# A change to a kernel

A Trainium2 kernel in raw Bass. Each change is traced through the code before it is run; then its result is given, and at the end why.

## The inputs

From the reference program:

~~~python
D_MODEL = 1024
BATCH = 1
SEQ = 256
DEPTH = 2
HEAD_DIM = 64
ATTN_SCALE = HEAD_DIM ** -0.5
SWA_HEADS = D_MODEL // 128
SWA_KV_HEADS = SWA_HEADS // 4
SWA_GROUP = SWA_HEADS // SWA_KV_HEADS
SWA_WINDOW = 128
SWA_BLOCK = 128
SC_WIDTH = D_MODEL // 2
SC_KSIZE = 3
MOBA_HEADS = D_MODEL // 128
MOBA_BLOCK = 256
MOBA_TOPK = 3
MOBA_QCHUNK = 32
N_ALIBI_HEADS = SWA_HEADS + MOBA_HEADS
FFN_HIDDEN = -(-8 * D_MODEL // (3 * 256)) * 256
ALPHA = (2 * DEPTH) ** 0.25
BETA = (8 * DEPTH) ** -0.25
LN_EPS = 1e-5
A_Q = SWA_HEADS * HEAD_DIM
A_KV = SWA_KV_HEADS * HEAD_DIM
C_QKV = MOBA_HEADS * HEAD_DIM
PROJ_SIZES = (A_Q, A_KV, A_KV,
              SC_WIDTH, SC_WIDTH, SC_WIDTH,
              C_QKV, C_QKV, C_QKV,
              D_MODEL, D_MODEL, D_MODEL)
PROJ_SPLITS = tuple(int(s) for s in np.cumsum(PROJ_SIZES)[:-1])
PROJ_WIDTH = int(sum(PROJ_SIZES))
GRID_W = 64
CTX_LEN = 256
N_MIXERS = 2
N_A_LAYERS = (DEPTH + 1) // 2
N_B_LAYERS = DEPTH // 2
CHUNK = 64
def setup_inputs(seed=0):
    out = dict(first_inputs(seed))
    for name, value in second_inputs(seed + 1).items():
        if name != "x":
            out[name + "_2"] = value
    return out
def setup_inputs(seed=0):
    import zlib
    import numpy as np
    out = dict(_drawn_inputs(seed))
    spreads = {}
    factors = {'attn_sinks': 8.0,
     'norm_mix_g_2': 5.526,
     'norm_ffn_g_2': 5.124,
     'final_norm_g_2': 2.714,
     'mlstm_conv_b_2': 8.0,
     'mlstm_igate_b_2': 8.0,
     'mlstm_head_norm_g_2': 8.0,
     'ret_group_norm_g_2': 8.0}
    for name, (base, spread) in spreads.items():
        noise = np.random.default_rng([zlib.crc32(name.encode()), seed]).standard_normal(out[name].shape)
        drawn = base * np.exp(spread * noise) if base else spread * noise
        out[name] = jnp.asarray(drawn.astype(out[name].dtype))
    for name, factor in factors.items():
        out[name] = (out[name] * factor).astype(out[name].dtype)
    return out
~~~

## The kernel

This version passes the check below. Parts that the changes do not touch are left out, as marked.

~~~python
import concourse.bass as bass
from concourse import mybir
from contextlib import ExitStack
F32 = mybir.dt.float32
U32 = mybir.dt.uint32
ALU = mybir.AluOpType
ACT = mybir.ActivationFunctionType
X_AXIS = mybir.AxisListType.X
P = 128
D = 1024
KT = D // P
SEQ = 256
TT = SEQ // P
# ... lines 14 to 19 left out
SCALE = HD ** -0.5
# ... lines 21 to 26 left out
EXPERTS = 16
# ... lines 28 to 35 left out
class BankPlan:
    REL, EV, TICK, HOLD = "rel", "ev", "tick", "hold"
# ... lines 38 to 41 left out
    def plan(self, stage, entries, times=1):
# ... lines 43 to 76 left out
    def full(self, stage, key, i=0):
        _, v, per, _, _ = self.units[stage, key]
        return i * per + v
    def free(self, stage, key, i=0):
        _, _, _, u, per = self.units[stage, key]
        return i * per + (u + 1)
    def emptied(self, stage, key, i=0):
# ... lines 84 to 105 left out
    banks = (("A", (5, 6)), ("B", (3, 7)), ("C", (1, 2)), ("D", (4,)))
    return [banks[i] for i in (2, 0, 1, 3)] if q in RUNS else banks
STREAMS = 2
CTX, LAT = 0, 1
DV = D // HEADS
CONV_TAPS = 5
GROUPS = EXPERTS // 4
SPLIT = D // 4
# ... lines 114 to 122 left out
           5: [("o", 1, 0)], 6: [("o", 1, 1)], 7: [("o", 1, 2)]}
BEHIND0 = [("o", 1, 3)]
BESIDE1 = {0: [("kv", 6)], 1: [("kv", 7)], 2: [("g", 0, 2)], 4: [("g", 0, 3)], 6: [("g", 1, 2)],
# ... lines 126 to 131 stand in the diff
        if t != tiles[0]:
            steps += [("rT", t - 1, 0), ("rT", t - 1, 1)]
        steps += [("wo", 0, t)] + [R] * (t == last) + [("wo", 1, t)] + [R] * (t == last)
# ... lines 135 to 141 left out
    banks = (("A", (5, 6)), ("B", (3, 7)), ("C", (1, 2)), ("D", (4,)))
    return [banks[n] for n in (2, 0, 1, 3)] if i == 0 else banks
def plan_second(banks):
    R = BankPlan.REL
    hT = [("hT", s, m) for s in (CTX, LAT) for m in range(4)]
    mix0 = list(hT)
# ... lines 148 to 150 left out
    mix0 += [("v", 0, t) for t in range(4)] + [R] + BEFORE0 + [("rbb",), ("aT",)]
    for h in range(HEADS + 1):
        if h < HEADS:
            mix0 += [("s", h, 0), ("s", h, 1), ("s", h, 2)]
        for key in BESIDE0.get(h, ()):
            mix0 += [key] + [R] * (key[2] == 3)
        if h:
            mix0 += [("h", h - 1, i) for i in range(4)]
    mix0 += BEHIND0 + [R] + [("yT", k) for k in range(KT)]
    mix0 += out_steps(range(4))
    banks.plan("mix0", mix0)
# ... lines 162 to 170 stand in the diff
        if h < HEADS:
            mix1 += [("s", h, 0), ("s", h, 1)]
        for key in BESIDE1.get(h, ()):
            mix1 += half_panel("kv", key[1]) if key[0] == "kv" else [key] + [R] * (key[2] == 3)
# ... lines 175 to 179 left out
    banks.release[banks.stage_panels["mix1"][0] + 4] = (banks.full("mix1", ("o", HEADS - 1)), 0, 0)
    plan_moe(banks, 1)
def expert_steps():
    steps = []
    for g in range(GROUPS):
# ... lines 185 to 187 left out
        steps += [("x", g + 1)] * (g + 1 < GROUPS) + [("y", a + 3)]
    return steps + [("c", GROUPS - 1)]
def besides(layer, kind, e):
    return (kind, e) == ("u", 1) or (layer, kind, e) == (1, "g", 1)
def plan_moe(banks, layer):
    R, EV = BankPlan.REL, BankPlan.EV
    src = streams_of(layer)
# ... lines 195 to 197 left out
    order = []
    for kind, e in expert_steps():
        if kind in "guy" and besides(layer, kind, e):
            order += [BankPlan.TICK, (kind, e)]
        elif kind in "guy":
            order += [EV, (kind, e), R]
        elif kind == "i":
            order += [("it",)] + [("idx", s) for s in src]
        elif kind == "r":
            order += [("rep",)]
# ... lines 208 to 214 stand in the diff
        return ctx.enter_context(nc.sbuf_tensor(name, shape, dt))
    def sem(name):
        return ctx.enter_context(nc.semaphore(name))
    ring, arena, ht, x, c, lnp, const, st = (S[n] for n in ("ring", "arena", "ht", "x", "c", "lnp", "const", "st"))
# ... lines 219 to 221 left out
    psum, pe_done, panel_in = S["psum"], S["pe_done"], S["panel_in"]
    one_col, rep_mat = const[:, 774:775], const[0:32, 776:904]
    router = view(S["par_both"][:, :], DEPTH, P)
    rtc, rt_bias = sb("rtc", [P, 3, KT, 32]), sb("rt_bias", [P, DEPTH, STREAMS, EXPERTS])
    rt_coef, rt_diag = sb("rt_coef", [P, 3, KT]), sb("rt_diag", [EXPERTS, DEPTH, STREAMS, EXPERTS])
    coef = view(st[:, 146:210], 4, STREAMS, KT)
    ss, rs = st[:, 0:4], st[:, 4:8]
    mods_ffn, gain_ffn = S["mods_ffn"], S["gain_ffn"]
    hT = view(ht[:, :], KT, 2 * SEQ)
    tokens = [c[:, 0, :], c[:, 1, :], x[:, 0, :], x[:, 1, :]]
    lflat = lnp[:, :, :].rearrange("p a b -> p (a b)")
    gb_moe = view(S["spare"][:, :], STREAMS, D)
# ... lines 234 to 239 left out
    xh0 = view(arena[:, 8224:12320], 4, D)
# ... lines 241 to 248 left out
    o_late = view(gb_moe[:, :, :].rearrange("p a b -> p (a b)"), 4, HALF)
# ... lines 250 to 260 left out
    y_four = view(arena[:, 2048:4096], STREAMS, D)
# ... lines 262 to 266 left out
    pick = view(ht[:, 0:2048], STREAMS, TT, GROUPS, P)
    spread_back = view(ht[:, 2048:4096], STREAMS, GROUPS, SEQ)
# ... lines 269 to 281 left out
    sel_m = view(arena[:, s0 + 992:s0 + 1024], STREAMS, GROUPS, 4)
    sel = view(arena[:, s0 + 200:s0 + 216], 2, STREAMS, GROUPS)
    qT, kT = view(arena[:, 0:2048], HEADS, SEQ), view(arena[:, 2048:6144], HEADS, 2 * SEQ)
    rv, rg = view(arena[:, 6144:10240], 4, D), view(arena[:, 10240:12288], TT, D)
    xh1 = view(arena[:, 12288:16384], 4, D)
# ... lines 287 to 308 left out
    names = ("gain_loaded", "wg_loaded", "gbias_clear", "gbias_loaded", "router_loaded", "ret_loaded",
             "decay_loaded", "gain_free", "squares_ready", "ms_ready", "rms_ready", "xh_ready", "conv_ready", "silu_ready",
             "wg_ready", "abs_ready", "softplus_ready", "rows_ready", "mdiag_ready", "exp_w_ready", "w_ready",
             "yt_ready", "head_ss_ready", "head_ms_ready", "head_rms_ready", "og_ready", "diag_ready", "streams_ready",
             "shift_ready", "aff_exp_ready", "aff_ready", "block_ready", "back_ready",
# ... lines 314 to 320 stand in the diff
    rows_saved, rows_in = sem("rows_saved"), [sem(f"rows_in_{b}") for b in range(2)]
    side_in = [sem(f"side_in_{h}") for h in range(2)]
    side_g_in = [sem(f"side_g_in_{h}") for h in range(2)]
    def sync(sp, load_panel):
        n = [banks.stage_panels["mix0"][0]]
        def halves(src):
            v = src.rearrange("(h k p) n -> h p k n", h=2, p=P)
            return [(slice(4 * h, 4 * h + 4), v[h]) for h in range(2)]
# ... lines 329 to 331 left out
        def experts(layer):
# ... lines 333 to 335 left out
            def beside_gate(ks):
                rows = w["g"][1].rearrange("(p j) n -> p j n", p=P)
                for k in ks:
                    sp.dma_start(side_g[k], rows[:, k, :]).then_inc(side_g_in[k // 4], 16)
            for kind, e in rest[:3] + [("u", 1)] + rest[3:]:
                rows = w[kind][e].rearrange("(p j) n -> p j n", p=P)
                if besides(layer, kind, e):
                    sp.wait_ge(pe_done, banks.full(f"mix{layer}", ("lgT",)))
                    for h in range(2):
                        r = 4 // len(side[h])
                        for i, part in enumerate(side[h]):
                            sp.dma_start(part, rows[:, 4 * h + r * i:4 * h + r * i + r, :]).then_inc(side_in[h], 8 * r)
# ... lines 348 to 350 left out
                if (layer, kind, e) == (1, "y", 0):
                    sp.wait_ge(pe_done, banks.full("mix1", ("yT", 3)))
                    beside_gate(range(7))
                for h in range(2):
# ... lines 355 to 357 left out
                    sp.dma_start(view(ring[:, slot, :], PANEL // D, D), rows[:, 4 * h:4 * h + 4, :]
# ... lines 359 to 372 left out
        for t, ready in ((0, Q["first_row_ready"]), (1, Q["final_ready"])):
            sp.wait_ge(ready, 1)
            sp.dma_start(out[0, P * t:P * t + P, :], x[:, t, :]).then_inc(S["out_stored"], 16)
    def gpsimd(pool):
        for l in range(DEPTH):
            pool.dma_start(view(router[:, l, :], KT, EXPERTS),
# ... lines 379 to 391 left out
        for h in range(HEADS):
            if h == 1:
                pool.wait_ge(pe_done, banks.full("mix0", ("aT",)))
# ... lines 395 to 397 left out
        pool.wait_ge(pe_done, banks.full("mix0", ("o", 1, 3)))
        for s in (CTX, LAT):
            pool.dma_start(gb[:, s, :], mods_rows[0, 1 - s:2 - s, 0:D].to_broadcast([P, D])).then_inc(gb_in, 16)
        pool.wait_ge(Q["gain_free"], 1)
        pool.dma_start(lnp[:, 0, :], I["ret_group_norm_g_2"].to_broadcast([P, D])).then_inc(Q["gain_loaded"], 16)
        pool.dma_start(logg, I["ret_decay_logit_2"].rearrange("a b h -> a (b h)").to_broadcast([P, 16])
                       ).then_inc(Q["decay_loaded"], 16)
        pool.wait_ge(pe_done, banks.full("mix1", ("hT", LAT, 3)))
        pool.dma_start(arena[:, 12288:14848], K["ret"]).then_inc(Q["ret_loaded"], 16)
        pool.dma_start(arena[:, 14848:15360], K["rope"]).then_inc(Q["ret_loaded"], 16)
        pool.wait_ge(pe_done, banks.full("mix1", ("g", 1, 3)))
        pool.dma_start(gb[:, LAT, :], mods_rows[1, 0:1, 0:D].to_broadcast([P, D])).then_inc(gb_in, 16)
        pool.wait_ge(pe_done, banks.full("exp1", ("g", 1)))
        pool.dma_start(c[:, 0, :], I["final_norm_g_2"].rearrange("(a d) -> a d", a=1).to_broadcast([P, D])
                       ).then_inc(Q["gain_loaded"], 16)
# ... lines 413 to 427 stand in the diff
            a = SEQ * (c == 3)
            right = made_right[c][:, k, :] if c in made_right else hT[:, 4 * (c in (2, 3)) + k, a:a + SEQ]
            return left, right
# ... lines 431 to 436 left out
        def gate_rows_bcast(stage, src, first):
            for m, (s, n) in enumerate((s, n) for s in src for n in range(2)):
                bank = open_bank(pe, stage, ("gbc", s, n))
                pe.wait_ge(Q["diag_ready"], first + m + 1)
                diag = gate_diag_of(stage)
# ... lines 442 to 448 stand in the diff
                slot = panel(0, HALF)
            for name, two in unit_banks(i):
                bank = open_bank(pe, "mix0", ("qk", i, name))
                for j, c in enumerate(two):
                    if part == 0 and c in (5, 6, 3, 7):
                        pe.wait_ge(Q["qk_sums_ready"], 4 * n + {5: 1, 6: 2, 3: 3, 7: 4}[c])
# ... lines 455 to 462 left out
        bank = open_bank(pe, "mix0", ("gr",))
        pe.wait_ge(Q["wg_ready"], 1)
        for k in range(KT):
            last = mm(bank, wg[:, k, :], hT[:, k, :], start=k == 0, stop=k == KT - 1)
        last.then_inc(pe_done, 1)
        bank = open_bank(pe, "mix0", ("rb",))
        pe.wait_ge(Q["router_loaded"], 32)
        pe.wait_ge(Q["rtc_ready"], 1)
        for l in range(DEPTH):
            for k in range(KT):
                last = mm(bank[0:EXPERTS, 2 * l:2 * l + 2], view(router[:, l, :], KT, EXPERTS)[:, k, :],
                          mods[l][:, 24 + k, :], start=l == 0 and k == 0, stop=l == DEPTH - 1 and k == KT - 1)
        last.then_inc(pe_done, 1)
        project("mix0", [(t, ("v", 0, t)) for t in range(4)], panel(0, HALF), hT)
# ... lines 477 to 497 left out
        def beside(stage, keys):
            for key in keys:
# ... lines 500 to 504 left out
                project(stage, [(key[2], key)], state["beside"], hT)
        beside("mix0", BEFORE0)
        wait_emptied(pe, "mix0", ("rb",))
        bank = open_bank(pe, "mix0", ("rbb",))
        mm(bank[:, 0:64], one_col[0:EXPERTS, :].to_broadcast([EXPERTS, P]), rt_diag[:, :, :, :].rearrange("p a b c -> p (a b c)"),
           start=True, stop=True).then_inc(pe_done, 1)
        pe.wait_ge(Q["rows_ready"], 1)
        bank = open_bank(pe, "mix0", ("aT",))
        for m, rows in enumerate((gate_rows, b_rows)):
            for t in range(4):
                last = nc.tensor.transpose(bank[:, 256 * m + 64 * t:256 * m + 64 * t + 64], rows[0:64, P * t:P * t + P],
# ... lines 516 to 603 left out
        def moe(layer):
            src = streams_of(layer)
            tiles = (0, 1, 2, 3) if layer == 0 else (2, 3)
            stage = f"moe{layer}"
            rows = 32 * len(tiles)
            wait_emptied(pe, f"mix{layer}", ("lgT",))
            bank = open_bank(pe, stage, ("lg",))
            nc.tensor.transpose(bank[:, 0:rows], logit_T[0:rows, :], ident[0:rows, 0:rows]).then_inc(pe_done, 1)
# ... lines 612 to 636 left out
            def up(kind, e):
                bank = open_bank(pe, stage, (kind, e))
                for k in range(KT):
# ... lines 640 to 658 left out
                    for m in range(n):
                        for j in range(4):
                            last = mm(bank[32 * j:32 * j + 32, SPLIT * m:SPLIT * m + SPLIT],
                                      (x_last if layer else x_four)[:, k, e % 4, SLOTS * m:SLOTS * m + SLOTS],
                                      row[:, SPLIT * j:SPLIT * j + SPLIT],
# ... lines 664 to 666 left out
            def down(e):
                pe.wait_ge(Q["hid_ready"], EXPERTS * layer + e + 1)
                bank = open_bank(pe, stage, ("y", e))
                for f in range(KT):
                    if f % 4 == 0:
                        slot = panel(0, D)
                    for m in range(n):
                        for j in range(4):
                            a = SPLIT * m + 32 * f
                            last = mm(bank[32 * j:32 * j + 32, SPLIT * m:SPLIT * m + SPLIT], hidT[:, e % 2, a:a + 32],
                                      slot[:, f % 4, SPLIT * j:SPLIT * j + SPLIT], start=f == 0 and m == 0,
                                      stop=f == KT - 1 and m == n - 1)
# ... lines 679 to 686 stand in the diff
                            mm(bank, spread_back[:, s, g, P * t:P * t + P], y_four[:, s, HALF * m:HALF * m + HALF],
                               start=True, stop=True).then_inc(pe_done, 1)
            for kind, e in expert_steps():
# ... lines 690 to 708 left out
                    gather(stage, e, ("x", e))
                else:
                    if e == 0:
# ... lines 712 to 718 stand in the diff
            for m in range(2):
                bank = open_bank(pe, "mix1", ("q", n, m))
                for h in range(2):
                    for k in range(KT):
# ... lines 723 to 733 stand in the diff
                h = 2 * (i - 1)
                for name in "ABCD":
                    wait_emptied(pe, "mix1", ("kv", i - 1, name))
# ... lines 737 to 739 left out
        for h in range(HEADS + 1):
# ... lines 741 to 744 left out
            if h < HEADS:
                for s in (CTX, LAT):
# ... lines 747 to 752 left out
            if h:
                pe.wait_ge(Q["w_ready"], HEADS + h)
                bank = open_bank(pe, "mix1", ("o", h - 1))
                for i in range(TT):
                    m = 0
                    for s, e in ((CTX, 2), (LAT, 0)):
# ... lines 759 to 770 left out
    def scalar(act):
        step, full_bank, wait_emptied = S["astep"], S["full_bank"], S["wait_emptied"]
        A = nc.scalar.activation
        def tile_ready(layer, t):
            for half in range(2):
                wait_emptied(act, f"exp{layer}", ("c", GROUPS - 1, t // 2, t % 2, half))
        def square(t, scratch):
            return A(scratch[:, t, :], tokens[t], ACT.Square, accum_out=ss[:, t:t + 1])
        def root(tiles, count):
            act.wait_ge(Q["ms_ready"], count)
            A(rs[:, tiles], rs[:, tiles], ACT.Sqrt).then_inc(Q["rms_ready"], 1)
        def rows(tiles, dst):
            for t in tiles:
                ins = A(dst[:, t, :], tokens[t], ACT.Copy, scale=rs[:, t:t + 1])
            ins.then_inc(Q["xh_ready"], 1)
        def tile_rows(layer, t, at):
            act.wait_ge(Q["tile_inv"], at)
            A(view(xh[:, t, :], KT, P), tokens[t].rearrange("a (p j) -> a j p", j=KT), ACT.Copy, scale=rs[:, t:t + 1]
              ).then_inc(Q["tile_xh"], 1)
        def tiles_in(layer, tiles):
            stage = f"mix{layer}"
            for t in tiles:
# ... lines 793 to 796 left out
                A(xh[:, t, :], tokens[t], ACT.Square, accum_out=ss[:, t:t + 1]).then_inc(Q["tile_squares"], 1)
                act.wait_ge(Q["tile_ms"], at)
                A(rs[:, t:t + 1], rs[:, t:t + 1], ACT.Sqrt).then_inc(Q["tile_rms"], 1)
# ... lines 800 to 802 left out
        def take(stage, key, dst, func=ACT.Copy, part=None, scale=1.0, i=0):
            bank, freed = full_bank(act, stage, key, i)
            bank = bank if part is None else bank[:, 0:part]
# ... lines 806 to 813 stand in the diff
                        k = 2 * m + j
                        ins = A(hT[:, k, SEQ * s:SEQ * s + SEQ], bank[:, SEQ * j:SEQ * j + SEQ], ACT.Identity,
                                scale=coef[:, n, s, k:k + 1], bias=shift_of(n, s, k))
                    ins.then_inc(freed, 1)
# ... lines 818 to 822 left out
        rows((0, 1), xh0)
        act.wait_ge(S["x_ready"], TT * DEPTH + 1)
        square(2, xh0).then_inc(Q["squares_ready"], 1)
        root(slice(2, 4), 1)
        act.wait_ge(Q["inv_ready"], 1)
        rows((2,), xh0)
        modulated("mix0", 0)
        for i in range(4):
# ... lines 831 to 833 left out
            A(qk_middle[0], bank[:, 0:SEQ], ACT.Copy).then_inc(Q["qk_first_ready"], 1)
# ... lines 835 to 845 left out
        step(A(t_rows[64:128, :], t_rows[64:128, :], ACT.Exp, scale=-1.0))
# ... lines 847 to 849 left out
        bank, freed = full_bank(act, "mix0", ("aT",))
        A(aT, view(bank[:, 0:256], 4, 64), ACT.Copy)
        step(A(em, view(bank[:, 256:512], 4, 64)[:, :, 0:40], ACT.Exp))
        A(st[:, 248:249], em[:, 0, 0:1], ACT.Copy).then_inc(freed, 1)
        wait_emptied(act, "mix0", ("aT",))
        for h in range(HEADS + 1):
            if h < HEADS:
                w = wbuf[h % 2]
                act.wait_ge(rows_in[h % 2], 16 * (h // 2 + 1))
                if h >= 2:
                    act.wait_ge(pe_done, banks.full("mix0", ("h", h - 2, 3)))
# ... lines 861 to 875 left out
                A(st[:, 249:250], em[:, 0, 0:1], ACT.Copy).then_inc(Q["exp_w_ready"], 1)
# ... lines 877 to 901 left out
        def moe(layer):
            src = streams_of(layer)
# ... lines 904 to 906 left out
            rows = 32 * len(tiles)
            bank, freed = full_bank(act, f"mix{layer}", ("lgT",))
            A(logit_T[0:rows, :], bank[0:rows, 0:P], ACT.Copy).then_inc(freed, 1)
# ... lines 910 to 913 left out
            gates_out(stage, src, gb_moe)
            def gathered(stage, key):
                for m, s in enumerate(src):
                    bank, freed = full_bank(act, stage, key + (s, 0))
                    for k in range(4):
                        ins = A((x_last if layer else x_four)[:, k, :, SLOTS * m:SLOTS * m + SLOTS], view(bank[:, P * k:P * k + P], 4, SLOTS),
                                ACT.Identity, scale=coef[:, 2 * layer + 1, s, k:k + 1],
# ... lines 921 to 924 left out
            width = SPLIT * len(src)
            for kind, e in expert_steps():
# ... lines 927 to 930 left out
                    A(sil_e[:, e % 2, 0:width], bank[:, 0:width], ACT.Silu).then_inc(freed, 1)
                elif kind == "x":
# ... lines 933 to 955 stand in the diff
            bank, _ = full_bank(act, "mix1", ("kv", i, "C"))
            A(kv_middle(i)[0], bank[:, 0:SEQ], ACT.Copy).then_inc(Q["kv_first_ready"], 1)
        act.wait_ge(Q["logg_abs_ready"], 1)
        step(A(logg_t, logg_t, ACT.Exp, scale=-1.0))
        A(logg_t, logg_t, ACT.Ln, bias=1.0).then_inc(Q["logg_sp_ready"], 1)
# ... lines 961 to 964 left out
        act.wait_ge(pe_done, banks.full("mix1", ("kv", 5, "D")))
        def ret_gate(n, t):
            take("mix1", ("g", n, t), rg[:, t - 2, HALF * n:HALF * n + HALF], ACT.Silu)
        for h in range(HEADS + 1):
            if h < HEADS:
                if h >= 2:
                    act.wait_ge(pe_done, banks.full("mix1", ("o", h - 2)))
                for m in range(4):
                    lg = logg[:, 8 * (m % 2) + h:8 * (m % 2) + h + 1]
                    ins = A(dec[:, h % 2, m, :], gaps[:, m, :], ACT.Exp, scale=lg)
# ... lines 975 to 983 left out
            if h:
                bank, freed = full_bank(act, "mix1", ("o", h - 1))
                A(ry[:, :, DV * (h - 1):DV * h], view(bank[:, 0:SEQ], TT, DV), ACT.Copy).then_inc(freed, 1)
# ... lines 987 to 992 left out
        tile_ready(1, 2)
        square(2, xh).then_inc(Q["squares_ready"], 1)
        tile_ready(1, 3)
        square(3, xh).then_inc(Q["squares_ready"], 1)
        root(slice(2, 4), 4)
        act.wait_ge(Q["inv_ready"], 4)
        A(x[:, 0, :], x[:, 0, :], ACT.Copy, scale=rs[:, 2:3]).then_inc(Q["first_row_ready"], 1)
# ... lines 1000 to 1007 left out
    def vector(dve):
        V = nc.vector
        step, full_bank, wait_emptied = S["vstep"], S["full_bank"], S["wait_emptied"]
        TS, STT, TTo = V.tensor_scalar, V.scalar_tensor_tensor, V.tensor_tensor
        count = {"diag": 0, "tiles": 0}
# ... lines 1013 to 1017 left out
        def mean_squares(tiles, count):
            dve.wait_ge(Q["squares_ready"], count)
            TS(rs[:, tiles], ss[:, tiles], 1.0 / D, RMS_EPS, ALU.mult, ALU.add).then_inc(Q["ms_ready"], 1)
        def inverse(tiles, count):
            dve.wait_ge(Q["rms_ready"], count)
            V.reciprocal(rs[:, tiles], rs[:, tiles]).then_inc(Q["inv_ready"], 1)
        def last_rms(count, dst, meanwhile=None):
            step(V.tensor_tensor_reduce(out=dst[:, 3, :], in0=tokens[3], in1=tokens[3], scale=1.0, scalar=0.0,
                                        op0=ALU.mult, op1=ALU.add, accum_out=ss[:, 3:4]))
            mean_squares(slice(2, 4), count)
            if meanwhile:
                meanwhile()
            inverse(slice(2, 4), count)
# ... lines 1031 to 1038 stand in the diff
                        k = 2 * m + j
                        ins = TS(hT[:, k, SEQ * s:SEQ * s + SEQ], bank[:, SEQ * j:SEQ * j + SEQ], coef[:, n, s, k:k + 1],
                                 shift_of(n, s, k), ALU.mult, ALU.add)
                    ins.then_inc(freed, 1)
        def diagonals(stage, layer, part, src):
            buf = gate_diag_of(stage)
            for m, (s, n) in enumerate((s, n) for s in src for n in range(2)):
                if m >= buf.shape[1]:
                    dve.wait_ge(pe_done, banks.full(stage, ("gbc", src[(m - 2) // 2], m % 2)))
# ... lines 1048 to 1050 left out
        def tiles_out(layer, src, tiles, gates):
# ... lines 1052 to 1054 left out
            for t in tiles:
# ... lines 1056 to 1059 left out
                for n in range(2):
# ... lines 1061 to 1064 left out
                    xs_ = tokens[t][:, HALF * n:HALF * n + HALF]
# ... lines 1066 to 1069 left out
                TS(rs[:, t:t + 1], ss[:, t:t + 1], 1.0 / D, RMS_EPS, ALU.mult, ALU.add).then_inc(Q["tile_ms"], 1)
                dve.wait_ge(Q["tile_rms"], at)
                V.reciprocal(rs[:, t:t + 1], rs[:, t:t + 1]).then_inc(Q["tile_inv"], 1)
# ... lines 1073 to 1079 left out
        def scales(n):
            for s in (CTX, LAT):
                if n % 2:
                    scale, gain = mods_ffn[:, n // 2, 1 - s, 8:16], gain_ffn[:, n // 2, :]
                else:
                    scale, gain = mods[n // 2][:, 8:16, 1 - s], par[:, 96 + 8 * (n // 2):104 + 8 * (n // 2)]
                step(STT(out=coef[:, n, s, :], in0=scale, scalar=1.0, in1=gain, op0=ALU.add, op1=ALU.mult))
# ... lines 1087 to 1090 left out
        last_rms(1, xh0, first_scales)
        last_row(xh0)
        step(V.memset(gate_bias, 0.0))
        V.memset(spot(8), 0.0).then_inc(Q["gbias_clear"], 1)
        modulated("mix0", 0)
        for s in (CTX, LAT):
            for m in range(4):
                wait_emptied(dve, "mix0", ("hT", s, m))
# ... lines 1099 to 1103 left out
        b11, b12, b21, b22 = (hT[:, 4 * r:4 * r + 4, SEQ * c:SEQ * c + SEQ] for r in range(2) for c in range(2))
        a11, a21, a12, a22 = query_key_panel(0)
        TTo(qk_right[5], b12, b11, ALU.subtract).then_inc(Q["h0_sums_ready"], 1)
        TTo(qk_left[5], a21, a22, ALU.add).then_inc(Q["qk_sums_ready"], 1)
        dve.wait_ge(Q["h0_sums_ready"], 1)
        TTo(qk_right[6], b22, qk_right[5], ALU.subtract).then_inc(Q["h0_sums_ready"], 1)
        dve.wait_ge(Q["qk_sums_ready"], 1)
        TTo(qk_left[6], qk_left[5], a11, ALU.subtract).then_inc(Q["qk_sums_ready"], 1)
        dve.wait_ge(Q["qk_sums_ready"], 2)
        TTo(qk_left[3], a12, qk_left[6], ALU.subtract).then_inc(Q["qk_sums_ready"], 1)
        TTo(qk_right[7], b22, b12, ALU.subtract).then_inc(Q["h0_sums_ready"], 1)
        TTo(a21, a11, a21, ALU.subtract).then_inc(Q["qk_sums_ready"], 1)
# ... lines 1116 to 1125 left out
        for i, (l, s) in enumerate(((0, CTX), (0, LAT), (1, LAT))):
# ... lines 1127 to 1136 left out
        def second_sums():
            dve.wait_ge(pe_done, banks.full("mix0", ("qk", 1, "A")) + 1)
            a11, a21, a12, a22 = query_key_panel(1)
            TTo(qk_left[5], a21, a22, ALU.add).then_inc(Q["qk_sums_ready"], 1)
            dve.wait_ge(Q["qk_sums_ready"], 5)
            TTo(qk_left[6], qk_left[5], a11, ALU.subtract).then_inc(Q["qk_sums_ready"], 1)
            dve.wait_ge(Q["qk_sums_ready"], 6)
            TTo(qk_left[3], a12, qk_left[6], ALU.subtract).then_inc(Q["qk_sums_ready"], 1)
            TTo(a21, a11, a21, ALU.subtract).then_inc(Q["qk_sums_ready"], 1)
        def query_key_parts(i):
            dve.wait_ge(Q["qk_first_ready"], i + 1)
# ... lines 1148 to 1187 left out
        bank, freed = full_bank(dve, "mix0", ("gr",))
        TS(gate_rows, bank, gate_bias, None, ALU.add).then_inc(freed, 1)
        wait_emptied(dve, "mix0", ("gr",))
        bank, freed = full_bank(dve, "mix0", ("rb",))
# ... lines 1192 to 1215 left out
        bank, freed = full_bank(dve, "mix0", ("rbb",))
# ... lines 1217 to 1308 left out
        def moe(layer):
# ... lines 1310 to 1318 left out
            for s in src:
                rows = view(logit, 4, EXPERTS)[:, 2 * s:2 * s + 2, :]
                ins = TTo(rows, rows, rt_bias[:, layer, s, :].unsqueeze(1).to_broadcast([P, 2, EXPERTS]), ALU.add)
# ... lines 1322 to 1324 left out
            TTo(lv, lv, spread(mx, EXPERTS), ALU.subtract).then_inc(Q["shift_ready"], 1)
# ... lines 1326 to 1328 left out
            for s in src:
                ins = TTo(aff2[:, :, 32 * s:32 * s + 16], view(logit, 4, EXPERTS)[:, 2 * s:2 * s + 2, :],
                          spread(lmax[:, 2 * s:2 * s + 2], EXPERTS), ALU.mult)
# ... lines 1332 to 1355 left out
            blocks(block_r, 4, EXPERTS)
# ... lines 1357 to 1368 left out
            for s in src:
                bank, freed = full_bank(dve, stage, ("idx", s))
                for t in range(TT):
                    ins = TS(pick[:, s, t, 1:GROUPS, :].rearrange("p a b -> p (a b)"), bank[:, 0:3 * P], tok_col[:, t:t + 1],
                             None, ALU.is_equal)
                ins.then_inc(freed, 1)
            def slots_known():
                bank, freed = full_bank(dve, stage, ("rep",))
                for w in range(2):
                    rows = view(bank[:, 64 * w:64 * w + 64], STREAMS, 8, 4)[:, :, 0:4, :]
                    ins = TTo(sel_m, rows, quad.unsqueeze(1).unsqueeze(1).to_broadcast([P, 2, 4, 4]), ALU.mult)
# ... lines 1380 to 1386 left out
            def ways_back():
                for s in src:
                    for g in range(GROUPS):
# ... lines 1390 to 1393 left out
            width = SPLIT * len(src)
# ... lines 1395 to 1403 left out
                wait_emptied(dve, stage, ("u", e))
                V.transpose(hidT[:, e % 2, 0:width], hid).then_inc(Q["hid_ready"], 1)
# ... lines 1406 to 1428 stand in the diff
                            wait_emptied(dve, stage, ("c", g, s, t, n))
            for kind, e in expert_steps():
# ... lines 1431 to 1439 left out
                    gathered(stage, ("x", e))
                elif kind == "c":
# ... lines 1442 to 1450 stand in the diff
            if n:
                dve.wait_ge(pe_done, banks.full("mix1", ("kv", 2 * n - 1, "A")) + 1)
# ... lines 1453 to 1477 left out
        for s in (CTX, LAT):
            for m in (0, 2):
                wait_emptied(dve, "mix1", ("hT", s, m))
            for m in (1, 3):
                wait_emptied(dve, "mix1", ("hT", s, m))
        b11, b12, b21, b22 = (hT[:, 4 * r:4 * r + 4, SEQ * c:SEQ * c + SEQ] for r in range(2) for c in range(2))
# ... lines 1484 to 1493 left out
        def rotate(heads, key, raw_keys):
# ... lines 1495 to 1501 left out
            dve.wait_ge(Q["kt_ready"], count["diag"] + 1)
            count["diag"] += 1
        for n in range(2):
            for m in range(2):
                h = 4 * n + 2 * m
                rotate(qT[:, h:h + 2, :], ("qs", n, m), [("q", n, m)])
# ... lines 1508 to 1550 left out
        for h in range(HEADS):
# ... lines 1552 to 1563 left out
            wait_emptied(dve, "mix1", ("s", h, LAT))
# ... lines 1565 to 1576 left out
        bank, freed = full_bank(dve, "mix1", ("yT", 3))
# ... lines 1578 to 1582 left out
        dve.wait_ge(Q["squares_ready"], 4)
# ... lines 1584 to 1586 left out
        dve.wait_ge(Q["inv_ready"], 4)
# ... lines 1588 to 1590 left out
def program(nc, I, K, out):
    banks = BankPlan()
    R, EV = BankPlan.REL, BankPlan.EV
# ... lines 1594 to 1597 left out
    def sevens(q, count=1):
# ... lines 1599 to 1606 left out
    layer = [(BankPlan.HOLD, BANKS - 1, ("adaG",))] + [("xT", t, m) for t in range(TT) for m in range(2)]
# ... lines 1608 to 1629 left out
    with ctx:
# ... lines 1631 to 1635 left out
        arena = sb("arena", [P, 16384])
# ... lines 1637 to 1732 left out
        pe_done = sem("pe_done")
# ... lines 1734 to 1757 left out
        S = dict(locals())
# ... lines 1759 to 1770 left out
        def open_bank(pe, stage, key, i=0):
# ... lines 1772 to 1774 left out
        def full_bank(eng, stage, key, i=0):
            eng.wait_ge(pe_done, banks.full(stage, key, i))
            b = banks.bank(stage, key)
            return psum[:, b, :], bank_free[b]
        def wait_emptied(eng, stage, key, i=0):
            eng.wait_ge(bank_free[banks.bank(stage, key)], banks.emptied(stage, key, i))
        S.update(open_bank=open_bank, full_bank=full_bank, wait_emptied=wait_emptied)
# ... lines 1782 to 1784 left out
        def layer_panels(l):
            def cols(name, off=0, n=HALF):
                return n, halves(w_in[l][:, COLS[name] + off:COLS[name] + off + n])
            def rows(src, k0, k1):
                v = src[k0 * P:k1 * P, :].rearrange("(h k p) n -> h p k n", h=2, p=P)
                return D, [(slice(h * (k1 - k0) // 2, (h + 1) * (k1 - k0) // 2), v[h]) for h in range(2)]
# ... lines 1791 to 1866 left out
        def _(pool):
            for dst, at, src in par_parts[4:]:
                pool.dma_start(dst[at:at + src.shape[0], :], src).then_inc(par_rest_loaded, 16)
            for l in range(DEPTH):
# ... lines 1871 to 1877 left out
                pool.wait_ge(pe_done, banks.full("layer", ("sv", FIRST["ff"] - 1, "D"), l))
# ... lines 1879 to 1899 left out
                pool.wait_ge(pe_done, banks.full("layer", ("sv", SEVENS - 1, "D"), l))
# ... lines 1901 to 1913 left out
            def transposes(stage, key, tiles, i=0):
                bank = open_bank(pe, stage, key, i)
                for m, src in enumerate(tiles):
                    last = nc.tensor.transpose(bank[0:src.shape[1], 128 * m:128 * m + src.shape[0]], src,
                                               ident[0:src.shape[0], 0:src.shape[0]])
                last.then_inc(pe_done, 1)
# ... lines 1920 to 2157 left out
        def _(act):
# ... lines 2159 to 2164 left out
            for l in range(DEPTH):
# ... lines 2166 to 2171 left out
                def exps(kind, z):
                    act.wait_ge(nmax_ready[kind], l + 1)
                    for h in range(HEADS):
                        for t, (a, b) in enumerate(((0, P), (P, 3 * P))):
                            last = A(z[:, h, a:b], z[:, h, a:b], ACT.Exp, bias=nmax[:, 8 * t + h:8 * t + h + 1],
                                     scale=SCALE, accum_out=sums[:, 8 * t + h:8 * t + h + 1])
                    return last
                def first_product(q):
# ... lines 2180 to 2182 left out
                    A(middle(q)[0], view(bank[:, 0:SEQ], 2, P), ACT.Copy).then_inc(first_ready, 1)
# ... lines 2184 to 2216 left out
                A(sink_e[:, 0:1], sink_e[:, 0:1], ACT.Copy).then_inc(exp_ready["a"], 1)
# ... lines 2218 to 2233 left out
                def root(n, t):
                    act.wait_ge(var_ready, 4 * l + 2 * n + t + 1)
                    A(rstd[:, t:t + 1], rstd[:, t:t + 1], ACT.Sqrt).then_inc(std_ready, 1)
# ... lines 2237 to 2267 left out
        def _(dve):
# ... lines 2269 to 2282 left out
            for l in range(DEPTH):
                def weight_sums(q):
# ... lines 2285 to 2288 left out
                    if q == FIRST["ga"]:
                        dve.wait_ge(pe_done, banks.full("layer", ("pta", 7), l))
                    elif q not in (0, FIRST["ff"]):
                        dve.wait_ge(pe_done, banks.full("layer", ("sv", q - 1, "A"), l) + 1)
# ... lines 2293 to 2498 left out
                def ada_columns():
                    bank, freed = full_bank(dve, "layer", ("adaGT",), l)
                    for n in range(2):
                        for h in range(2):
                            q = 2 * n + h
                            rows = view(bank[:, 0:SEQ], 2, P)[:, :, 32 * q:32 * q + 6].rearrange("p j a -> p a j")
# ... lines 2505 to 2515 left out
                dve.wait_ge(pe_done, banks.full("layer", ("ptc", 7), l))
# ... lines 2517 to 2625 left out
                dve.wait_ge(pe_done, banks.full("layer", ("sv", SEVENS - 1, "D"), l))
# ... lines 2627 to 2702 left out
    arrays, I, K = {}, {}, {}
# ... lines 2704 to 2706 left out
        I[name] = nc.dram_tensor(f"in_{name}", a.shape, mybir.dt.from_np(a.dtype), kind="ExternalInput").ap()
# ... lines 2708 to 2714 left out
~~~

## The check

Each version is built for the chip and then run in the instruction-level simulator with its race detector on. The run must end, and the outputs must be finite and agree with the reference within bounds. A version can fail by a data race, a semaphore race, a deadlock, NaN or inf, wrong values, a read of memory that it has not written, or a refusal by the build. The simulator fills memory that was never written with NaN and refuses most reads of bytes that still belong to an earlier tile.

## Change 1, to the kernel above

~~~diff
--- before.py
+++ after.py
@@ -126,6 +126,8 @@
            8: [("g", 1, 3)]}
 def streams_of(layer):
     return (CTX, LAT) if layer == 0 else (LAT,)
+def streams_back(layer, g):
+    return (LAT, CTX) if layer == 0 and g == GROUPS - 1 else streams_of(layer)
 def out_steps(tiles):
     R, last, steps = BankPlan.REL, tiles[-1], []
     for t in tiles:
@@ -162,9 +164,10 @@
     for m in (2, 3):
         banks.release[banks.stage_panels["mix0"][0] + m] = (banks.full("mix0", ("h", HEADS - 1, 3)), 0, 0)
     plan_moe(banks, 0)
-    mix1 = list(hT)
+    mix1 = [("hT", LAT, m) for m in range(4)]
     for n in range(2):
-        mix1 += [("q", n, 0), ("q", n, 1), R, ("qs", n, 0), ("qs", n, 1)]
+        mix1 += [("q", n, 0), ("q", n, 1), R] + [("hT", CTX, m) for m in range(4) if n == 0]
+        mix1 += [("qs", n, 0), ("qs", n, 1)]
     for i in range(6):
         mix1 += half_panel("kv", i) + [("ks", i - 1)] * (1 <= i <= 4)
     for h in range(HEADS + 1):
@@ -208,7 +211,7 @@
         elif kind == "x":
             order += [("x", e, s, m) for m in range(2) for s in src]
         else:
-            order += [("c", e, s, t, n) for s in src for t in range(TT) for n in range(2)]
+            order += [("c", e, s, t, n) for s in streams_back(layer, e) for t in range(TT) for n in range(2)]
     banks.plan(f"exp{layer}", order)
 def second_block(nc, ctx, banks, I, K, out, S):
     def sb(name, shape, dt=F32):
@@ -314,7 +317,8 @@
              "hid_ready", "raw_ready", "logg_abs_ready", "logg_sp_ready", "logg_ready", "decay_ready",
              "kt_ready", "final_ready", "inv_ready", "half_ready", "tile_squares", "tile_ms", "tile_rms", "tile_inv",
              "tile_xh", "rtc_ready", "hT_sums_ready", "kv_sums_ready", "kv_first_ready", "h0_sums_ready",
-             "qk_sums_ready", "qk_first_ready", "first_row_ready")
+             "qk_sums_ready", "qk_first_ready", "first_row_ready", "ctx_xh_ready",
+             "lat_weighted")
     Q = {n: sem(n) for n in names}
     gb_in = sem("gb_in")
     mods_rows = S["mods_rows"]
@@ -413,15 +417,13 @@
     def tensor(pe):
         mm, panel, state, transposes = nc.tensor.matmul, S["panel"], S["state"], S["transposes"]
         open_bank, wait_emptied = S["open_bank"], S["wait_emptied"]
-        def norm_T(stage, n, src):
-            for s, count in ((CTX, 1), (LAT, 3)):
-                pe.wait_ge(Q["xh_ready"], 3 * (n // 2) + count)
-                for m in range(4):
-                    transposes(stage, ("hT", s, m), [src[:, 2 * s + t, P * k:P * k + P] for k in (2 * m, 2 * m + 1)
-                                                     for t in range(TT)])
-            for s in (CTX, LAT):
-                for m in range(4):
-                    wait_emptied(pe, stage, ("hT", s, m))
+        def stream_T(stage, s, src):
+            for m in range(4):
+                transposes(stage, ("hT", s, m), [src[:, 2 * s + t, P * k:P * k + P] for k in (2 * m, 2 * m + 1)
+                                                 for t in range(TT)])
+        def stream_turned(stage, s):
+            for m in range(4):
+                wait_emptied(pe, stage, ("hT", s, m))
         def factors(c, k, slot, made_left, made_right):
             row = view(slot[:, 4 * (c in (2, 4)) + k, :], 2, 2, P)[:, :, 1 if c in (4, 7) else 0, :]
             left = made_left[c][:, k] if c in made_left else row
@@ -442,7 +444,12 @@
                 mm(bank, one_col.to_broadcast([P, P]), diag[:, m % diag.shape[1]].rearrange("p a b -> p (a b)"),
                    start=True, stop=True).then_inc(pe_done, 1)
         pe.wait_ge(S["const_rest_loaded"], 16)
-        norm_T("mix0", 1, xh0)
+        pe.wait_ge(Q["xh_ready"], 1)
+        stream_T("mix0", CTX, xh0)
+        pe.wait_ge(Q["xh_ready"], 3)
+        stream_T("mix0", LAT, xh0)
+        stream_turned("mix0", CTX)
+        stream_turned("mix0", LAT)
         for i in range(4):
             n, part = i // 2, i % 2
             if part == 0:
@@ -679,8 +686,11 @@
                     if f % 4 == 3:
                         last.then_inc(pe_done, 1)
             def back(g):
-                wait_emptied(pe, stage, ("y", 4 * g + 3))
-                for s in src:
+                for s in streams_back(layer, g):
+                    if layer == 0 and g == GROUPS - 1 and s == LAT:
+                        pe.wait_ge(Q["lat_weighted"], 1)
+                    else:
+                        wait_emptied(pe, stage, ("y", 4 * g + 3))
                     for t in range(TT):
                         for m in range(2):
                             bank = open_bank(pe, stage, ("c", g, s, t, m))
@@ -712,7 +722,9 @@
                         pe.wait_ge(Q["back_ready"], layer + 1)
                     back(e)
         moe(0)
-        norm_T("mix1", 3, xh1)
+        pe.wait_ge(Q["xh_ready"], 5)
+        stream_T("mix1", LAT, xh1)
+        stream_turned("mix1", LAT)
         hT_lat = view(ht[:, :], KT, 2, SEQ)[:, :, 1, :]
         for n in range(2):
             slot = panel(0, HALF)
@@ -723,11 +735,15 @@
                         last = mm(bank[:, SEQ * h:SEQ * h + SEQ], slot[:, k, P * (2 * m + h):P * (2 * m + h + 1)],
                                   hT_lat[:, k, :], start=k == 0, stop=k == KT - 1)
                 last.then_inc(pe_done, 1)
+            if n == 0:
+                pe.wait_ge(Q["ctx_xh_ready"], 1)
+                stream_T("mix1", CTX, xh1)
             for m in range(2):
                 wait_emptied(pe, "mix1", ("q", n, m))
                 bank = open_bank(pe, "mix1", ("qs", n, m))
                 h = 4 * n + 2 * m
                 mm(bank, swap_mat, qT[:, h:h + 2, :], start=True, stop=True).then_inc(pe_done, 1)
+        stream_turned("mix1", CTX)
         for i in range(6):
             key_value(i)
             if 1 <= i <= 4:
@@ -806,8 +822,8 @@
             if len(dst.shape) == 3:
                 bank = view(bank, dst.shape[1], dst.shape[2])
             A(dst, bank, func, scale=scale).then_inc(freed, 1)
-        def modulated(stage, n):
-            for s in (CTX, LAT):
+        def modulated(stage, n, streams=(CTX, LAT)):
+            for s in streams:
                 for m in (0, 2):
                     bank, freed = full_bank(act, stage, ("hT", s, m))
                     for j in range(2):
@@ -933,23 +949,29 @@
                     gathered(stage, ("x", e))
             A(st[:, 242:243], rs[:, 2:3], ACT.Sqrt)
         moe(0)
+        tile_ready(0, 2)
+        square(2, xh1)
+        tile_ready(0, 3)
+        square(3, xh1).then_inc(Q["squares_ready"], 1)
+        root(slice(2, 4), 2)
+        act.wait_ge(Q["inv_ready"], 2)
+        rows((2,), xh1)
+        modulated("mix1", 2, (LAT,))
         for t in (0, 1):
             tile_ready(0, t)
             ins = square(t, xh1)
         ins.then_inc(Q["squares_ready"], 1)
-        root(slice(0, 2), 2)
-        tile_ready(0, 2)
-        square(2, xh1).then_inc(Q["squares_ready"], 1)
-        act.wait_ge(Q["inv_ready"], 2)
-        rows((0, 1), xh1)
-        root(slice(2, 4), 3)
+        root(slice(0, 2), 3)
         act.wait_ge(Q["inv_ready"], 3)
-        rows((2,), xh1)
-        modulated("mix1", 2)
+        for t in (0, 1):
+            ins = A(xh1[:, t, :], tokens[t], ACT.Copy, scale=rs[:, t:t + 1])
+        ins.then_inc(Q["ctx_xh_ready"], 1)
         for n in range(2):
             for m in range(2):
                 h = 4 * n + 2 * m
                 take("mix1", ("q", n, m), qT[:, h:h + 2, :], scale=DV ** -0.5)
+            if n == 0:
+                modulated("mix1", 2, (CTX,))
         def first_product(i):
             if i:
                 wait_emptied(act, "mix1", ("kv", i - 1, "C"))
@@ -1031,8 +1053,8 @@
             dve.wait_ge(Q["inv_ready"], count)
         def last_row(dst):
             TS(dst[:, 3, :], tokens[3], rs[:, 3:4], None, ALU.mult).then_inc(Q["xh_ready"], 1)
-        def modulated(stage, n):
-            for s in (CTX, LAT):
+        def modulated(stage, n, streams=(CTX, LAT)):
+            for s in streams:
                 for m in (1, 3):
                     bank, freed = full_bank(dve, stage, ("hT", s, m))
                     for j in range(2):
@@ -1406,23 +1428,33 @@
             def weighted(e):
                 bank, freed = full_bank(dve, stage, ("y", e))
                 q = e % 4
+                if layer == 0 and e == EXPERTS - 1:
+                    for s in (LAT, CTX):
+                        for j in range(4):
+                            cols, r = slice(SPLIT * j, SPLIT * j + SPLIT), slice(32 * j, 32 * j + 32)
+                            ins = TTo(y_four[32 * q:32 * q + 32, s, cols], bank[r, SPLIT * s:SPLIT * s + SPLIT],
+                                      gb_moe[r, s, cols], ALU.mult)
+                        ins.then_inc(Q["lat_weighted"] if s == LAT else freed, 1)
+                    return
                 for j in range(4):
                     cols, r = slice(SPLIT * j, SPLIT * j + SPLIT), slice(32 * j, 32 * j + 32)
                     ins = TTo(y_four[32 * q:32 * q + 32, s0:, cols], view(bank[r, 0:width], len(src), SPLIT),
                               gb_moe[r, s0:, cols], ALU.mult)
                 ins.then_inc(freed, 1)
             def added(g):
-                for s in src:
+                for s in streams_back(layer, g):
                     for t in range(TT):
                         for n in range(2):
                             bank, freed = full_bank(dve, stage, ("c", g, s, t, n))
                             xs_ = tokens[2 * s + t][:, HALF * n:HALF * n + HALF]
                             TTo(xs_, xs_, bank, ALU.add).then_inc(freed, 1)
-                        if layer == 0 and g == GROUPS - 1 and s == LAT:
-                            if t == 0:
-                                mean_squares(slice(0, 2), 2)
-                            else:
-                                inverse(slice(0, 2), 2)
+                            if layer == 0 and g == GROUPS - 1 and s == CTX and t == 0:
+                                if n == 0:
+                                    mean_squares(slice(2, 4), 2)
+                                else:
+                                    inverse(slice(2, 4), 2)
+                                    dve.wait_ge(Q["inv_ready"], 2)
+                                    last_row(xh1)
                 for s in src:
                     for t in range(TT):
                         for n in range(2):
@@ -1442,9 +1474,10 @@
                     added(e)
             V.memset(spot(1), 0.0).then_inc(Q["gain_free"], 1)
         moe(0)
-        last_rms(3, xh1)
-        last_row(xh1)
-        modulated("mix1", 2)
+        modulated("mix1", 2, (LAT,))
+        mean_squares(slice(0, 2), 3)
+        inverse(slice(0, 2), 3)
+        modulated("mix1", 2, (CTX,))
         def key_value_sums(n):
             n_panel = banks.stage_panels["mix1"][0] + 2 + n
             dve.wait_ge(panel_in[n_panel % RING], 32 * (n_panel // RING + 1))
~~~

### Trace

1. Hunks in order.
- `streams_back(layer, g)`: new; gives (LAT, CTX) for layer 0, g = 3.
- `plan_second`: the mix1 order becomes hT LAT 0-3, q(0,0), q(0,1), R, hT CTX 0-3, qs(0,0), qs(0,1), and so on.
- `plan_moe`: the last `c` units of layer 0 run LAT first.
- Semaphores `ctx_xh_ready` and `lat_weighted` are added.
- PE: `norm_T` is split into `stream_T` and `stream_turned`; mix0 keeps waits 1 and 3.
- PE `back`: for LAT it waits on `lat_weighted`, for CTX on the y15 bank being emptied.
- PE mix1: wait `xh_ready` 5, LAT transposes, q(0), wait `ctx_xh_ready`, CTX transposes, qs(0); `stream_turned` CTX comes before `key_value`.
- ACT: `modulated` takes streams; LAT norm first, CTX norm later, both in `xh1`, `ss`, `rs`.
- DVE: `modulated` takes streams; `weighted(15)` is split by stream; `added(3)` runs the LAT statistics and `last_row(xh1)`; the mix1 head is reordered.

2. Does the plan match PE program order? For c in group 3, plan, PE `back` and DVE `added` all use `streams_back`, then t, then n: LAT(0,0), LAT(0,1), LAT(1,0), LAT(1,1), then four CTX units. In mix1, PE opens four LAT, q(0,0), q(0,1), four CTX, qs(0,0), qs(0,1), then q(1,0), q(1,1), qs(1,0), qs(1,1). The plan lists the same, so the `pe_done` targets agree.

3. Can the split of `weighted(15)` expose unwritten `y_four`? q = 3, rows 96:128. For s = 1 it reads bank columns 256:512, for s = 0 columns 0:256, the same columns as the old two-stream view. Four ops j = 0..3 per stream; the fourth LAT op increments `lat_weighted`, the fourth CTX op increments `freed`. VectorE is strict FIFO per the Trainium skill's TensorE page, and experts 12 to 14 were weighted earlier. PE waits 1 for LAT, and the y15 bank's emptied count for CTX. The CTX half of the bank keeps it unfreed until its last read. This closes.

4. Semaphore counts of the mix1 norm.
- `squares_ready` is 1 after mix0. `square(3)` makes it 2 and the CTX pair makes it 3; the final waits from 4 on still fit.
- `ms_ready`, `rms_ready` and `inv_ready` go 1, 2 (LAT), 3 (CTX), so the final 4 fits.
- `xh_ready` is 3 after mix0. ACT's `rows((2,), xh1)` and DVE's `last_row(xh1)` make 4 and 5 in either order, and PE waits 5, which needs both.
- `ctx_xh_ready` has one increment, after tile 1, and one wait.

5. Does `added(3)` block on itself? At CTX t = 0, n = 0, DVE waits `squares_ready` 2. ACT raises it after `tile_ready(0, 2)` and `tile_ready(0, 3)`, which need only the four LAT adds, already issued. `ms_ready` 2 lets ACT take the root, and `rms_ready` 2 arrives while DVE waits after the next add. PE needs only bank frees. There is no cycle. `last_row` reads `tokens[3]`, ordered by the chain DVE add, `bank_free`, ACT square, `squares_ready`, DVE wait. It reads `rs[:, 3:4]` after `inv_ready` 2. Its target `xh1[:, 3, :]` was ACT's square scratch, ordered by the same `squares_ready`.

6. Can LAT `modulated` overwrite `spread_back`? hT LAT for k = 5 is ht 2816:3072, and `spread_back` for CTX, g = 3 is 2048 + 768 = 2816:3072, an exact overlap. ACT writes k = 5 after the full count of ("hT", LAT, 2). PE issues that transpose after every CTX matmul of `back(3)`, and the Trainium skill's TensorE page has MATMULs complete in program order. The overlap is ordered.

7. The `rs` columns: ACT's `A(st[:, 242:243], rs[:, 2:3], ACT.Sqrt)` closes moe(0) and precedes `square(3)`, whose increment gates DVE's rewrite of `rs[:, 2:4]`. CTX columns 0:2 are rewritten after `squares_ready` 3. Both are ordered.

8. Who else uses `xh1`? It is `arena[:, 12288:16384]`, so tile 0 is 12288:13312, tile 1 is 13312:14336, tile 2 is 14336:15360 and tile 3 is 15360:16384. The Pool queue holds:
`pool.wait_ge(pe_done, banks.full("mix1", ("hT", LAT, 3)))`
`pool.dma_start(arena[:, 12288:14848], K["ret"])`
`pool.dma_start(arena[:, 14848:15360], K["rope"])`.
The diff does not touch these lines. Under the old plan, hT LAT 3 was the eighth and last hT transpose unit of mix1, so its count meant that all four tiles had been read. Under the new plan it is the fourth unit, with q(0,0), q(0,1) and hT CTX 0-3 after it.

9. Is that DMA held back by something else? Pool's earlier waits are on `gain_free` (raised at the end of DVE moe(0)) and mix0 counts; none concerns the CTX norm. Once LAT unit 3 completes, Pool may issue the write of 12288:14848. At that point ACT is in `modulated("mix1", 2, (LAT,))`, which itself waits for LAT units 0 and 2. After that come `square(t, xh1)` for t = 0, 1, writing 12288:14336, then, after `inv_ready` 3, the two scaled copies into the same bytes. PE then reads 12288:14336 in `stream_T("mix1", CTX, xh1)`. ACT waits for no `ret_loaded` between these, nor does PE before the CTX transposes, and Pool waits for neither `ctx_xh_ready` nor a CTX unit. The DMA write is therefore unordered with ACT's writes and PE's reads, on every schedule.

10. What would the values be? Either the decay tables in columns 12288:14336 are overwritten by normalised rows, or the rows are overwritten before transposition. Both are finite corruption, but the race detector stands in front of them.

11. `stream_turned("mix1", CTX)` comes before `key_value(0)`, and q uses only `hT_lat`, so hT reads are covered. The CTX hT slots overlap `pick` and `spread_back`, last read before the mix1 transposes.

12. Weighing: counts, bank order, the split weighting and the hT overlap all hold. The one fault is the Pool wait whose key ceased to be the last transpose. It allows a DMA into `xh1` tiles 0 and 1 while they are still to be written and read. The expected first failure is a data race on arena 12288:14336 between the `K["ret"]` load and ACT or PE.

Verdict before the run: it fails with a data race (chance of passing: 3 in 100).

### Result

The version failed with a data race.

~~~text
RaceCondition: Single-core race (core 0)
WRITE(arena) without proper synchronization with prior op WRITE(arena) which is Activation instruction #557, but this WRITE is only synchronized with Activation instructions through #552. The current op is SDMA packets on SWDGE queue 0 (qPoolDynamic) engines 0,1,2,3,4,5,6,7,8,9,10,11,12,13,14,15 (#61 on engine 0).
Prior Instruction I-13551 : ACT Activation wait:S[bank_free_5]>=81 out=[dt.float32@arena_set+12288:[[16384, 128], [1, 1024]], dt.float32@st_set:[[256, 128], [1, 1]]] in=[dt.float32@c_set:[[2048, 128], [1, 1024]], 0, 1, 0] func=ActivationFunctionType.Square 
Current Instruction I-875 :  PL DMACopy wait:S[pe_done]>=728 out=[dt.float32@arena_set+12288:[[16384, 128], [1, 2560]]] in=[dt.float32@const_ret_set:[[2560, 128], [1, 2560]]] queue=qPoolDynamic mode=Copy oob_is_err=True cce_op=AluOpType.bypass single_packet=False ant_dge_precooked=False  update:S[ret_loaded]+=16
~~~

## Trying a fix

Step 9 found it: DMA I-875, released at `pe_done` 728, meets Activation #557, the tile 0 `Square` at arena 12288, while synchronised only through #552. A repair must wait for the last transpose reading `xh1`, now ("hT", CTX, 3); its count also covers the activations.

~~~diff
--- before.py
+++ after.py
@@ -407,5 +407,5 @@
         pool.dma_start(logg, I["ret_decay_logit_2"].rearrange("a b h -> a (b h)").to_broadcast([P, 16])
                        ).then_inc(Q["decay_loaded"], 16)
-        pool.wait_ge(pe_done, banks.full("mix1", ("hT", LAT, 3)))
+        pool.wait_ge(pe_done, banks.full("mix1", ("hT", CTX, 3)))
         pool.dma_start(arena[:, 12288:14848], K["ret"]).then_inc(Q["ret_loaded"], 16)
         pool.dma_start(arena[:, 14848:15360], K["rope"]).then_inc(Q["ret_loaded"], 16)
~~~

The new count follows all eight transposes, and the CTX ones follow `ctx_xh_ready`, hence both squares and both scaled copies; all writes and reads of `xh1` then precede the two loads. PE reaches that unit without needing the tables as far as the printed lines show, so no cycle is expected. The remaining risk is a left-out reader of `ret_loaded` placed early, or a second race behind this one in the reordered norm. Both look unlikely. Chance of passing: 87 in 100.

The patched version passed the check.

The pass confirms that the later key removes the reported race and ends without a deadlock; the patched version was not run on a chip. The patch cures the fault. It gives up the overlap of both table loads with the `q` units of n = 0 and the CTX transposes. The `K["rope"]` load, 14848:15360, lies in tile 2 alone, so issued first it could keep the LAT 3 wait, provided that no left-out line takes the first 16 of `ret_loaded` as a sign that `K["ret"]` has landed; that order was not run.

## Why change 1 failed

The rule, taken from the code and the message, is that a reused buffer's wait must cover its last user. Before the change `mix1 = list(hT)` put LAT 3 last of the eight transpose units, so one count stood for all of `xh1`. A chip would be exposed too: the Trainium skill's DMA page gives the issuing engine's semaphore wait as the ordering. Actual corruption there is not run.

The trace in hindsight. The forecast was right, and by the real cause. Steps 8 and 9 decided it, and they hold; the two `q` units came after LAT 3 before the change as well. The message confirms the ACT square as one party; PE's reads and the scaled copies are likely further pairs that it does not name. The patched version, which differs from the failing one only in the wait key, settles in the simulator the doubts of steps 2 to 7 and 11 on counts, bank order, the split of `weighted` and the overlap at ht 2816:3072. The wrong values of step 10 are not run.

To carry over. When a change reorders units or delays part of a buffer's use, look up every wait, on untouched queues too, that names one unit as a stand-in for the last one, and check that it still comes after all writers and readers of the bytes to be reused.
